# A change to a kernel

A Trainium2 kernel in raw Bass. Each change is traced through the code before it is run; then its result is given, and at the end why.

## The inputs

From the reference program:

~~~python
D_MODEL = 1024
BATCH = 1
SEQ = 512
DEPTH = 2
GRID_W = 64
WIN_ROWS = 8
WIN_COLS = 16
NA_HEADS = 16
NA_HEAD_DIM = D_MODEL // NA_HEADS
DIFF_HEADS = 8
DIFF_HEAD_DIM = D_MODEL // (2 * DIFF_HEADS)
Q_BLOCK = 128
N_BUCKETS = 32
MAX_DISTANCE = 128
N_GROUPS = 4
EXPERTS_PER_GROUP = 4
N_EXPERTS = N_GROUPS * EXPERTS_PER_GROUP
TOP_K_INNER = 2
D_EXPERT = 512
MOE_BLOCK = 256
N_MIXERS = 2
N_NA_LAYERS = (DEPTH + 1) // 2
N_DIFF_LAYERS = DEPTH // 2
RMS_EPS = 1e-6
kernel_name = 'hybrid_natten_diffattn_hmoe_encoder'
_drawn_inputs = setup_inputs
def setup_inputs(seed: int = 0) -> dict:
    key = jax.random.key(seed)
    ks = jax.random.split(key, 26)
    f32 = jnp.float32
    D = D_MODEL
    def nrm(k, shape, scale):
        return jax.random.normal(k, shape, f32) * scale
    return {
        'x': nrm(ks[0], (BATCH, SEQ, D), 1.0),
        'mix_norm_g': 1.0 + nrm(ks[1], (DEPTH, D), 0.02),
        'ffn_norm_g': 1.0 + nrm(ks[2], (DEPTH, D), 0.02),
        'na_w_qkv': nrm(ks[3], (N_NA_LAYERS, D, 3 * D), D ** -0.5),
        'na_w_o': nrm(ks[4], (N_NA_LAYERS, D, D), D ** -0.5),
        'na_q_g': 1.0 + nrm(ks[5], (N_NA_LAYERS, NA_HEAD_DIM), 0.02),
        'na_k_g': 1.0 + nrm(ks[6], (N_NA_LAYERS, NA_HEAD_DIM), 0.02),
        'na_rpb': nrm(ks[7], (N_NA_LAYERS, NA_HEADS, 2 * WIN_ROWS - 1, 2 * WIN_COLS - 1), 0.1),
        'diff_w_qkv': nrm(ks[8], (N_DIFF_LAYERS, D, 3 * D), D ** -0.5),
        'diff_w_o': nrm(ks[9], (N_DIFF_LAYERS, D, D), D ** -0.5),
        'diff_q_g': 1.0 + nrm(ks[10], (N_DIFF_LAYERS, DIFF_HEAD_DIM), 0.02),
        'diff_k_g': 1.0 + nrm(ks[11], (N_DIFF_LAYERS, DIFF_HEAD_DIM), 0.02),
        'diff_lq1': nrm(ks[12], (N_DIFF_LAYERS, DIFF_HEAD_DIM), 0.1),
        'diff_lk1': nrm(ks[13], (N_DIFF_LAYERS, DIFF_HEAD_DIM), 0.1),
        'diff_lq2': nrm(ks[14], (N_DIFF_LAYERS, DIFF_HEAD_DIM), 0.1),
        'diff_lk2': nrm(ks[15], (N_DIFF_LAYERS, DIFF_HEAD_DIM), 0.1),
        'diff_subln_g': 1.0 + nrm(ks[16], (N_DIFF_LAYERS, 2 * DIFF_HEAD_DIM), 0.02),
        'rel_bias': nrm(ks[17], (N_BUCKETS, DIFF_HEADS), 0.1),
        'router_group_w': nrm(ks[18], (DEPTH, D, N_GROUPS), D ** -0.5),
        'router_group_b': nrm(ks[19], (DEPTH, N_GROUPS), 0.01),
        'router_expert_w': nrm(ks[20], (DEPTH, D, N_EXPERTS), D ** -0.5),
        'router_expert_b': nrm(ks[21], (DEPTH, N_EXPERTS), 0.01),
        'moe_w_gate': nrm(ks[22], (DEPTH, N_EXPERTS, D, D_EXPERT), D ** -0.5),
        'moe_w_up': nrm(ks[23], (DEPTH, N_EXPERTS, D, D_EXPERT), D ** -0.5),
        'moe_w_down': nrm(ks[24], (DEPTH, N_EXPERTS, D_EXPERT, D), D_EXPERT ** -0.5),
    }
def setup_inputs(seed=0):
    import zlib
    import numpy as np
    out = dict(_drawn_inputs(seed))
    spreads = {}
    factors = {'na_k_g': 2.792,
     'diff_k_g': 2.886,
     'diff_lq2': 5.484,
     'diff_subln_g': 2.852,
     'router_group_b': 2.847}
    for name, (base, spread) in spreads.items():
        noise = np.random.default_rng([zlib.crc32(name.encode()), seed]).standard_normal(out[name].shape)
        drawn = base * np.exp(spread * noise) if base else spread * noise
        out[name] = __import__('jax').numpy.asarray(drawn.astype(out[name].dtype))
    for name, factor in factors.items():
        out[name] = (out[name] * factor).astype(out[name].dtype)
    return out
~~~

## The kernel

This version passes the check below. Parts that the changes do not touch are left out, as marked.

~~~python
import math
from collections import namedtuple
from contextlib import ExitStack, contextmanager
import numpy as np
import concourse.bass as bass
from concourse import mybir
# ... lines 7 to 12 stand in the diff
D = 1024
SEQ = 512
TT = SEQ // P
KD = D // P
CH = 512
GRID_W = 64
ROWS = SEQ // GRID_W
WIN_ROWS, WIN_COLS = 8, 16
HD = 64
NG = D // HD
PAIRS = NG // 2
DIFF_HEADS = 8
N_BUCKETS, MAX_DISTANCE = 32, 128
N_GROUPS, PER_GROUP = 4, 4
NE = N_GROUPS * PER_GROUP
# ... lines 28 to 30 left out
EPS = 1e-6
# ... lines 32 to 35 left out
BLOCKS = SEQ // P
MORE = BLOCKS - 1
# ... lines 38 to 43 left out
COFF_PAD = 16
TAB_C = 63
TAB_R = TAB_C * ROWS
# ... lines 47 to 62 left out
def constants():
# ... lines 64 to 76 left out
    for n, (q0, k0) in enumerate([(0, 0), (GRID_W - TILE_COLS, GRID_W - 2 * TILE_COLS)]):
# ... lines 78 to 80 left out
        seen = (k[None, :] >= start[:, None]) & (k[None, :] < start[:, None] + WIN_COLS)
# ... lines 82 to 86 left out
class Seen:
# ... lines 88 to 92 left out
    def next(self, name):
        n = self.now(name)
        self.n[name] = self.n.get(name, 0) + 1
        return n
    @contextmanager
    def turns(self, i, times, per):
        start = dict(self.n)
        self.extra = {k: i * v for k, v in per.items()}
        yield
        self.extra = {}
        for k in set(start) | set(self.n) | set(per):
            had = self.n.get(k, 0) - start.get(k, 0)
            assert had == per.get(k, 0), (k, had, per.get(k, 0))
            self.n[k] = start.get(k, 0) + per.get(k, 0) * times
Further = namedtuple("Further", "slots hits rows rows_read xg xT_full xT w w_used up silu hid hT_full hT "
                     "y_full y y_written y_got step one")
def build(nc, x_in, mix_g, ffn_g, na_qkv, na_o, na_qg, na_kg, na_rpb, df_qkv, df_o, df_qg, df_kg,
          lq1, lk1, lq2, lk2, subln_g, rel_bias, rg_w, rg_b, re_w, re_b, w_gate, w_up, w_down,
          const_in, bucket_in, out):
# ... lines 112 to 117 stand in the diff
            return nc.dram_tensor(name, shape, F32, kind="Internal").ap()
        rpb_table = scratch("rpb_table", [2 * NG * ROWS, TAB_R])
        dist_bias = scratch("dist_bias", [DIFF_HEADS, 2 * SEQ])
        h_rows = scratch("h_rows", [SEQ, D])
# ... lines 122 to 136 stand in the diff
        wr = sb("wr", [P, KD, 20])
        br = sb("br", [P, 20])
        ss = sb("ss", [P, TT, 2, NG])
# ... lines 140 to 184 left out
        ident, before, ones, iota, mask = (view(n) for n in ("ident", "before", "ones", "iota", "mask"))
# ... lines 186 to 192 left out
        na_bias = [bias[:, 0], bias[:, 1], spare[:, 0:BIAS_W], spare[:, BIAS_W:2 * BIAS_W]]
        qk_of = [[qkT, spare[:, 2048:3072].rearrange("p (s n) -> p s n", s=2)],
                 [qkT, work[:, 4096:5120].rearrange("p (s n) -> p s n", s=2)]]
# ... lines 196 to 201 stand in the diff
        y_sb = work[:, 3584:4608]
# ... lines 203 to 216 stand in the diff
        const_loaded, param_loaded = sem("const_loaded"), sem("param_loaded")
        x_loaded = [sem(f"x_loaded_{t}") for t in range(TT)]
        x_in_order, gain_loaded, router_loaded = sem("x_in_order"), sem("gain_loaded"), sem("router_loaded")
        squared, rstd_ready, h_ready = sem("squared"), sem("rstd_ready"), sem("h_ready")
# ... lines 221 to 226 stand in the diff
        sq_ready, sq_read, norms_ready = sem("sq_ready"), sem("sq_read"), sem("norms_ready")
        qkv_ready = sem("qkv_ready")
        stage_ready = sem("stage_ready")
        q_full, k_full, oT_full = sem("q_full"), sem("k_full"), sem("oT_full")
        qT_ready, kT_ready, oT_ready = sem("qT_ready"), sem("kT_ready"), sem("oT_ready")
        scores_full, scores_taken = sem("scores_full"), sem("scores_taken")
        pT_full = [sem(f"pT_full_{n}") for n in range(2)]
        pT_taken = [sem(f"pT_taken_{n}") for n in range(2)]
        v_full, v_taken = sem("v_full"), sem("v_taken")
        bias_loaded = [sem(f"bias_loaded_{n}") for n in range(4)]
        bias_masked, max_ready = sem("bias_masked"), sem("max_ready")
        exp_ready, mixed = sem("exp_ready"), sem("mixed")
        o_sq_ready, o_mean_ready = sem("o_sq_ready"), sem("o_mean_ready")
        o_root_ready, o_ready = sem("o_root_ready"), sem("o_ready")
        x_mixed, h_written = sem("x_mixed"), sem("h_written")
        group_shifted, gate_shifted, gate_exps = sem("group_shifted"), sem("gate_shifted"), sem("gate_exps")
        chosen_ready, hits_ready = sem("chosen_ready"), sem("hits_ready")
        rows_ready, over_ready = sem("rows_ready"), sem("over_ready")
        slots_ready, xg_loaded, xT_ready = sem("slots_ready"), sem("xg_loaded"), sem("xT_ready")
        silu_ready, hid_ready = sem("silu_ready"), sem("hid_ready")
        y_written = sem("y_written")
        y_loaded = [sem(f"y_loaded_{t}") for t in range(TT)]
        x_done, out_written = sem("x_done"), sem("out_written")
        mo = [Further(*(sem(f"{name}_{layer}") for name in Further._fields)) for layer in range(2)]
        dve_step, pool_step = sem("dve_step"), sem("pool_step")
        dve_waited, pool_waited = sem("dve_waited"), sem("pool_waited")
        per_layer = [3 + NE, 3 + NE, 2 + NE]
        def qkv_use(layer, s, i):
            return per_layer[s] * layer + 1 + i
        def out_use(layer, s):
            return per_layer[s] * layer + 3
        def expert_use(layer, s, e):
# ... lines 259 to 264 stand in the diff
        def fullest(engine, layer):
            engine.wait_ge(over_ready, layer + 1)
            return engine.value_load(over[0:1, 0:1], min_val=0, max_val=SEQ)
        block = ctx.enter_context(nc.Block())
        @block.sync
        def _(sp):
            def load(s, use, src, k):
                if not (isinstance(use, int) and use == 1):
                    sp.wait_ge(chunk_done[s], use - 1)
                for b in range(2):
                    dst = wring[:, s, b * 2048:(b + 1) * 2048].rearrange("p (k n) -> p k n", k=k // 2)
                    sp.dma_start(dst, src[:, b * (k // 2):(b + 1) * (k // 2), :]).then_inc(w_loaded[s][b], 16)
            def cols(w, c):
                return w.rearrange("(k p) n -> p k n", p=P)[:, :, c * CH:(c + 1) * CH]
            def expert(w, e):
                return w[bass.ds(e, 1)].rearrange("o (k p) n -> p (o k) n", p=P)
            def bias_pair(j):
                for n in range(2):
# ... lines 283 to 285 left out
                    for masked, a, w, first in ((0, 0, 256, 0), (1, 256, 384, -TILE_COLS), (0, 640, 256, -TILE_COLS)):
                        at = (masked * NG + head) * ROWS * TAB_R + (first + COFF_PAD) * ROWS
# ... lines 288 to 351 left out
        def _(pool):
            seen = Seen()
# ... lines 354 to 386 left out
            for masked, (a, z) in enumerate(((0, 2 * WIN_COLS - 1), (WIN_COLS // 2 - 1, WIN_COLS // 2 - 1 + WIN_COLS))):
                for r in range(ROWS):
                    n = masked * ROWS + ROWS - 1 - r
                    at = n % 4 * TAB_R + (COFF_PAD + a) * ROWS
# ... lines 391 to 468 left out
        def _(act):
            seen = Seen()
            def full(b):
                act.wait_ge(bank_full[b], seen.next(bank_full[b]) + 1)
            def read(b, ins):
                ins.then_inc(bank_read[b], 1)
                seen.next(bank_read[b])
            def both(**times):
                return {k: n for b, n in times.items() for k in (bank_full[int(b[1:])], bank_read[int(b[1:])])}
            def load_gain(g):
                act.dma_start(g_bc[:], g.rearrange("(o d) -> o d", o=1).to_broadcast([P, D])).then_inc(gain_loaded, 16)
            def load_router(layer):
                for n, (w, b) in enumerate(((rg_w, rg_b), (re_w, re_b))):
# ... lines 482 to 487 stand in the diff
                        act.wait_ge(*square_ready(t))
# ... lines 489 to 498 stand in the diff
                return bank(b).rearrange("p (t n) -> p t n", t=TT)[:, :, ::-1]
            def copy_qT(layer, j, m):
# ... lines 501 to 503 left out
            def copy_pT(dst, n, count):
                act.wait_ge(pT_full[n], count)
                act.activation(dst, bank((1, 6)[n], dst.shape[-1]), ACT.Copy).then_inc(pT_taken[n], 1)
            def copy_oT(layer, j):
                act.wait_ge(oT_full, j + (PAIRS * layer + 1))
                dst = oT[:, bass.ds(j, 1), :].rearrange("p o n -> p (o n)")
                if layer == 0:
                    act.activation(dst.rearrange("p (r t c) -> p t c r", r=ROWS, t=TT),
                                   tiles_reversed(0).rearrange("p t (c r) -> p t c r", r=ROWS), ACT.Copy
                                   ).then_inc(oT_ready, 1)
                else:
                    act.activation(dst.rearrange("p (t n) -> p t n", t=TT), tiles_reversed(0), ACT.Copy,
                                   scale=gcol[:, 4:5]).then_inc(oT_ready, 1)
            load_gain(mix_g[0])
            load_router(0)
            for layer in range(2):
                norm_and_turn(2 * layer, (lambda t: (x_loaded[t], 16)) if layer == 0 else (lambda t: (x_done, t + 1)))
# ... lines 521 to 526 stand in the diff
                    act.wait_ge(lam_sums, 2)
# ... lines 528 to 533 stand in the diff
                        if t < TT - 1:
                            full(t)
                        else:
                            act.wait_ge(chunk_done[c % 3], qkv_use(layer, c % 3, c // 3))
                        if c < 4:
# ... lines 539 to 544 stand in the diff
                    def copies(j, n, back=False):
                        for t in (0, 2):
                            copy_pT(na_pT[:, n, SCORE_AT[t]:SCORE_AT[t + 1]], 0, j * 4 + (2 * n + t // 2 + 1))
# ... lines 548 to 576 left out
                else:
                    def copy_tile(j, t):
                        copy_pT(df_pT[:, t % 2, :], t % 2, j * 2 + (4 * PAIRS + t // 2 + 1))
                    def step(j, m, first=False, second=False, last=False):
                        for t in range(TT):
# ... lines 582 to 587 left out
                            act.wait_ge(max_ready, j * TT + (NG + t + 1))
# ... lines 589 to 601 left out
                    step(PAIRS - 1, 1, last=True)
                    for t in range(2, TT):
# ... lines 604 to 609 stand in the diff
                act.wait_ge(group_shifted, layer + 1)
                act.activation(g_ex, g_off, ACT.Exp).then_inc(gate_exps, 1)
# ... lines 612 to 615 left out
                def silu_of(e):
                    act.wait_ge(chunk_done[0], expert_use(layer, 0, e))
                    act.activation(silu, bank(0), ACT.Silu).then_inc(silu_ready, 1)
                def results(e):
                    act.wait_ge(y_written, e * 16 + (NE * 16 * layer + 16))
                    full(2)
                    read(2, act.activation(y_sb[:, 0:CH], bank(2), ACT.Copy))
                    act.wait_ge(chunk_done[2], expert_use(layer, 2, e))
                    read(3, act.activation(y_sb[:, CH:D], bank(3), ACT.Copy))
                    act.wait_ge(bank_read[3], seen.now(bank_read[3]))
                    act.dma_start(y_rows[bass.ds(e * P, P)], y_sb).then_inc(y_written, 16)
# ... lines 627 to 641 stand in the diff
                    with act.Fori(0, NE) as e:
                        with act.Fori(0, MORE) as b:
                            q = e * MORE + b
                            act.wait_ge(mo[layer].up, q + 1)
                            act.activation(silu, bank(0), ACT.Silu).then_inc(mo[layer].silu, 1)
                            act.wait_ge(mo[layer].hT_full, q + 1)
                            act.activation(hidT.rearrange("p k n -> p (k n)"), bank(2), ACT.Copy
                                           ).then_inc(mo[layer].hT, 1)
                            act.wait_ge(mo[layer].y_full, q + 1)
                            act.activation(y_sb[:, 0:CH], bank(3), ACT.Copy)
# ... lines 652 to 657 stand in the diff
            def link(ins, step=dve_step):
                ins.then_inc(step, 1)
                dve.wait_ge(step, seen.next(step) + 1)
            def full(b, alone=False):
                dve.wait_ge(bank_full[b], seen.next(bank_full[b]) + 1)
                if alone:
                    dve.sem_inc(dve_waited, 1)
# ... lines 665 to 670 stand in the diff
                    dve.wait_ge(gain_loaded, 16 * (n + 1))
                dve.scalar_tensor_tensor(h[:, t, :], x[:, t, :], rstd[:, t:t + 1], g_bc[:], ALU.mult,
                                         ALU.mult).then_inc(h_ready, 1)
            def copy_kT(layer, j, m):
                dve.wait_ge(k_full, j + (PAIRS * layer + 1))
                dve.tensor_scalar(qk_of[layer][m][:, 1, :], bank(0), gcol[:, 2 * layer + 1:2 * layer + 2], None,
                                  ALU.mult).then_inc(kT_ready, 1)
            def bc(v, n):
                return v.unsqueeze(2).to_broadcast([P, v.shape[1], n])
# ... lines 680 to 685 stand in the diff
                                         lam[:, n:n + 1]).then_inc(lam_sums, 1)
            for n in range(2):
                full(4 + n)
                read(4 + n, dve.tensor_copy(dist_sb[:, n * CH:(n + 1) * CH], psum[0:DIFF_HEADS, 4 + n, :]))
            dve.wait_ge(bank_read[5], seen.now(bank_read[5]))
            dve.sem_inc(dist_built, 1)
            dve.wait_ge(lam_exps, 1)
# ... lines 693 to 707 stand in the diff
                            a, z = SCORE_AT[t], SCORE_AT[t + 1]
                            if t == 0:
# ... lines 710 to 714 left out
                            dve.tensor_tensor_reduce(
                                na_s[:, n, a:z], bank(2 + t, z - a), na_bias[2 * m + n][:, BIAS_AT[t]:BIAS_AT[t] + z - a],
                                1.0, LOWEST, ALU.add, ALU.max, top[:, n, t:t + 1]).then_inc(scores_taken, 1)
                        dve.wait_ge(scores_taken, j * 8 + (4 * n + 4))
                        dve.tensor_scalar(ntop[:, n, :], top[:, n, :], -1.0, None, ALU.mult).then_inc(max_ready, 1)
                    def copies(j, n):
                        for t in (1, 3):
                            a, z = SCORE_AT[t], SCORE_AT[t + 1]
                            dve.wait_ge(pT_full[1], j * 4 + (2 * n + t // 2 + 1))
                            dve.tensor_copy(na_pT[:, n, a:z], bank(6, z - a)).then_inc(pT_taken[1], 1)
# ... lines 725 to 753 left out
                else:
# ... lines 755 to 811 left out
                    step(PAIRS - 1, 1, last=True)
                    mix(PAIRS - 1, 1, TT - 1)
                    o_last(PAIRS - 2)
# ... lines 815 to 823 stand in the diff
                            full(4 + t)
                        else:
                            dve.wait_ge(chunk_done[n], out_use(layer, n))
                        if n == 0:
                            read(4 + t, dve.tensor_tensor(xs, bank(4 + t), xs, ALU.add))
                        else:
                            dve.tensor_tensor(xs, bank(4 + t), xs, ALU.add).then_inc(x_mixed, 1)
# ... lines 831 to 867 left out
                dve.tensor_scalar(tok_row[:], bank(6, NE), float(NO_TOKEN), None, ALU.add).then_inc(rows_ready, 1)
# ... lines 869 to 877 left out
                link(dve.tensor_reduce(g_sum, g_ex, AX_X, ALU.add))
                link(dve.reciprocal(g_top, g_sum))
                link(dve.tensor_scalar(e_den, e_exp, 1.0, None, ALU.add))
# ... lines 881 to 900 stand in the diff
                    dve.wait_ge(slots_ready, layer + 1)
                    link(dve.scalar_tensor_tensor(slot_f, beyond, -1.0, rank_of, ALU.mult, ALU.add), further.step)
                    link(dve.scalar_tensor_tensor(slot_f, first_of, float(MORE), slot_f, ALU.mult, ALU.add), further.step)
                    dve.tensor_scalar(slot_over[:], slot_f.rearrange("p a t -> p (a t)"), float(FAR_ROW - P), None, ALU.add
                                      ).then_inc(further.slots, 1)
                    dve.wait_ge(y_written, 16 * NE * (layer + 1) + 16)
# ... lines 907 to 914 left out
                    dve.wait_ge(further.rows_read, MORE)
                    dve.tensor_scalar(tok_over[:], bank(6, MORE * NE), float(NO_TOKEN), None, ALU.add
                                      ).then_inc(further.rows, 1)
                    with dve.Fori(0, NE) as e:
                        with dve.Fori(0, MORE) as b:
                            q = e * MORE + b
                            dve.wait_ge(further.xT_full, q + 1)
                            dve.tensor_copy(xT[:, 0:4, :].rearrange("p k n -> p (k n)"), bank(4))
                            dve.tensor_copy(xT[:, 4:8, :].rearrange("p k n -> p (k n)"), bank(5)
# ... lines 924 to 929 stand in the diff
                                                  ALU.mult, ALU.add))
                    dve.scalar_tensor_tensor(x[:, t, :], y_got[:, t, 1, :], gate[:, 1, t:t + 1], x[:, t, :],
# ... lines 932 to 939 stand in the diff
            def wait_read(b):
                n = seen.now(bank_read[b])
                if not (isinstance(n, int) and n == 0):
                    pe.wait_ge(bank_read[b], n)
            def fill(b, counted=True):
                wait_read(b)
                if counted:
                    seen.next(bank_read[b])
            def loaded(s, b, use):
                pe.wait_ge(w_loaded[s][b], use * 16)
            def transpose_h(n, t):
                pe.wait_ge(h_ready, TT * n + t + 1)
                for b in range(2):
                    to = 2 * (t % 2) + b
                    fill(to)
                    for k in range(4):
# ... lines 956 to 970 stand in the diff
                    fill(4, counted=False)
                wait_read(2 * (t % 2) + 1)
                for k in range(KD):
                    ins = pe.matmul(psum[:, 4, t * 20:(t + 1) * 20], hT[:, k, t * P:(t + 1) * P], wr[:, k, :],
                                    start=k == 0, stop=k == KD - 1)
                if t == TT - 1:
                    ins.then_inc(bank_full[4], 1)
# ... lines 978 to 988 left out
            def transpose_o():
                four_tiles(0, o_sb).then_inc(oT_full, 1)
            pe.wait_ge(const_loaded, 16)
            for layer in range(2):
                for t in range(TT):
                    transpose_h(2 * layer, t)
                if layer == 0:
                    pe.wait_ge(param_loaded, 16 * N_PARAM)
                    for n in range(2):
                        fill(4 + n)
                        pe.matmul(psum[0:DIFF_HEADS, 4 + n, :], relb, bkt[:, n * CH:(n + 1) * CH], start=True,
                                  stop=True).then_inc(bank_full[4 + n], 1)
                for b in range(8):
# ... lines 1002 to 1008 stand in the diff
                    def scores(j, m, n, tiles, first=False):
                        if n == 0 and 0 in tiles:
                            pe.wait_ge(kT_ready, j + 1)
                        at = n * HD
# ... lines 1013 to 1084 left out
                else:
                    def scores(j, m, t):
# ... lines 1087 to 1089 left out
                        for c in range(2):
                            pe.wait_ge(scores_taken, j * 8 + (8 * PAIRS + 2 * t + c - 3))
                            at = c * HD
# ... lines 1093 to 1150 left out
                    for j in range(PAIRS - 2, PAIRS):
                        pe.wait_ge(o_ready, j + 1)
                        pe.wait_ge(oT_ready, j + PAIRS)
                        transpose_o()
# ... lines 1155 to 1168 stand in the diff
                transpose_h(2 * layer + 1, 3)
                route(layer, 3)
# ... lines 1171 to 1178 left out
                ins.then_inc(bank_full[5], 1)
                pe.wait_ge(hits_ready, 2 * layer + 2)
                fill(6, counted=False)
                for a in range(2):
                    for t in range(TT):
                        ins = pe.matmul(bank(6, NE), hits[a][:, t, :], tok_hot[a][:, t, :],
                                        start=a == 0 and t == 0, stop=a == 1 and t == TT - 1)
# ... lines 1186 to 1204 stand in the diff
                    fill(1)
                    for k in range(KF):
                        ins = pe.transpose(psum[:, 1, k * P:(k + 1) * P], hid[:, k * P:(k + 1) * P], ident)
                    ins.then_inc(bank_full[1], 1)
                def down(e):
                    wait_read(1)
                    use = expert_use(layer, 2, e)
                    for n in range(2):
# ... lines 1213 to 1218 left out
                        ins.then_inc(chunk_done[2] if n else bank_full[2], 1)
                def expert(e, first=False, last=False):
                    pe.wait_ge(xT_ready, e + (NE * layer + 1))
                    up(0, 0, e)
                    up(1, 6, e)
                    if not last:
                        transpose_x(e + 1)
                    if not first:
                        down(e - 1)
                    transpose_hid(e)
# ... lines 1229 to 1235 stand in the diff
                down(NE - 1)
                with pe.If(fullest(pe, layer) > P):
# ... lines 1238 to 1246 left out
                    with pe.Fori(0, NE) as e:
                        with pe.Fori(0, MORE) as b:
                            q = e * MORE + b
                            pe.wait_ge(further.xg, q * 16 + 16)
# ... lines 1251 to 1266 left out
                            for n in range(2):
                                for k in range(KF):
                                    at = k * D + n * CH
# ... lines 1270 to 1289 left out
~~~

## The check

Each version is built for the chip and then run in the instruction-level simulator with its race detector on. The run must end, and the outputs must be finite and agree with the reference within bounds. A version can fail by a data race, a semaphore race, a deadlock, NaN or inf, wrong values, a read of memory that it has not written, or a refusal by the build. The simulator fills memory that was never written with NaN and refuses most reads of bytes that still belong to an earlier tile.

## Change 1, to the kernel above

~~~diff
--- before.py
+++ after.py
@@ -7,6 +7,7 @@
 ALU = mybir.AluOpType
 ACT = mybir.ActivationFunctionType
 F32 = mybir.dt.float32
+F32R = mybir.dt.float32r
 I32 = mybir.dt.int32
 AX_X = mybir.AxisListType.X
 P = 128
@@ -112,6 +113,14 @@
     with ExitStack() as ctx:
         def sb(name, shape, dt=F32):
             return ctx.enter_context(nc.sbuf_tensor(name, shape, dt))
+        twins = {}
+        def sb_with_twin(name, shape):
+            at = -(-nc.sbuf_base // 32) * 32
+            t = sb(name, shape)
+            twins[name] = nc.alloc_sbuf_tensor_at(name + "_rounded", shape, F32R, offset=at)
+            return t
+        def rounded(ap):
+            return bass.AP(twins[ap.tensor.name], ap.offset, ap.ap)
         def sem(name):
             return ctx.enter_context(nc.semaphore(name))
         def scratch(name, shape):
@@ -122,15 +131,15 @@
         y_over = scratch("y_over", [NE * MORE * P, D])
         y_rows = scratch("y_rows", [NE * P, D])
         x = sb("x", [P, TT, D])
-        wring = sb("wring", [P, 3, KD * CH])
-        qkv = sb("qkv", [P, TT, 3 * D])
-        hT = sb("hT", [P, KD, SEQ])
+        wring = sb_with_twin("wring", [P, 3, KD * CH])
+        qkv = sb_with_twin("qkv", [P, TT, 3 * D])
+        hT = sb_with_twin("hT", [P, KD, SEQ])
         oT = hT
-        h = sb("h", [P, TT, D])
-        work = sb("work", [P, 5120])
+        h = sb_with_twin("h", [P, TT, D])
+        work = sb_with_twin("work", [P, 5120])
         bias = sb("bias", [P, 2, BIAS_W])
         stage = sb("stage", [P, 2, TT, P])
-        qkT = sb("qkT", [P, 2, SEQ])
+        qkT = sb_with_twin("qkT", [P, 2, SEQ])
         o_sb = sb("o_sb", [P, TT, P])
         g_bc = sb("g_bc", [P, D])
         cst = sb("cst", [P, CONST_W])
@@ -196,6 +205,7 @@
         sq = work[:, 0:1024].rearrange("p (u n) -> p u n", u=2)
         xg = work[:, 0:1024]
         xT = work[:, 1024:2048].rearrange("p (k n) -> p k n", k=KD)
+        xT_low = qkT[:].rearrange("p a n -> p (a n)").rearrange("p (k n) -> p k n", k=KD)
         silu = work[:, 2048:2560]
         hid = work[:, 2560:3072]
         hidT = work[:, 3072:3584].rearrange("p (k n) -> p k n", k=KF)
@@ -203,14 +213,16 @@
         hits = [o_sb[:], stage[:, 0]]
         flat = qkv[:].rearrange("p t n -> p (t n)")
         y_got = flat[:, 0:8 * D].rearrange("p (t a n) -> p t a n", t=TT, a=2)
+        w_up_hi = flat[:, 0:2 * KD * CH].rearrange("p (s n) -> p s n", s=2)
         w_over = flat[:, 0:3 * KD * CH].rearrange("p (s n) -> p s n", s=3)
         table = qkv[0:NG, :, D:D + 4 * TAB_R]
-        rpb_sb = work[0:NG, 1024:1024 + 465].rearrange("p (r c) -> p r c", r=2 * WIN_ROWS - 1)
-        bkt = work[0:N_BUCKETS, 1536:1536 + 2 * SEQ]
-        dist_sb = work[0:DIFF_HEADS, 2560:2560 + 2 * SEQ]
-        relb = work[0:N_BUCKETS, 3584:3584 + DIFF_HEADS]
-        lvec = work[:, 3600:3600 + 4 * HD].rearrange("p (a n) -> p a n", a=4)
-        lprod = work[:, 3856:3856 + 2 * HD].rearrange("p (a n) -> p a n", a=2)
+        flat_bias = bias[:].rearrange("p a n -> p (a n)")
+        bkt = flat_bias[0:N_BUCKETS, 0:2 * SEQ]
+        rpb_sb = flat_bias[0:NG, 1024:1024 + 465].rearrange("p (r c) -> p r c", r=2 * WIN_ROWS - 1)
+        relb = flat_bias[0:N_BUCKETS, 1504:1504 + DIFF_HEADS]
+        lvec = flat_bias[:, 1520:1520 + 4 * HD].rearrange("p (a n) -> p a n", a=4)
+        lprod = o_sb[:, 0:2, 0:HD]
+        dist_sb = qkT[0:DIFF_HEADS].rearrange("p a n -> p (a n)")
         psum = ctx.enter_context(nc.psum_tensor("psum", [P, 8, CH], F32))
         def bank(b, w=CH):
             return psum[:, b, 0:w]
@@ -221,6 +233,10 @@
         lam_sums, lam_exps, gains_scaled = sem("lam_sums"), sem("lam_exps"), sem("gains_scaled")
         dist_built, table_written = sem("dist_built"), sem("table_written")
         w_loaded = [[sem(f"w_loaded_{s}{b}") for b in range(2)] for s in range(3)]
+        w_hi_ready, w_split, half_done = sem("w_hi_ready"), sem("w_split"), sem("half_done")
+        up_hi_ready, up_split = sem("up_hi_ready"), sem("up_split")
+        x_turned, xT_hi_ready = sem("x_turned"), sem("xT_hi_ready")
+        hT_hi_ready, oT_hi_ready, oT_split = sem("hT_hi_ready"), sem("oT_hi_ready"), sem("oT_split")
         chunk_done = [sem(f"chunk_done_{s}") for s in range(3)]
         bank_full = [sem(f"bank_full_{b}") for b in range(8)]
         bank_read = [sem(f"bank_read_{b}") for b in range(8)]
@@ -259,6 +275,12 @@
             return e + (per_layer[s] * (layer + 1) - NE + 1)
         def w_cols(s):
             return wring[:, s, :].rearrange("p (k n) -> p k n", k=KD)
+        w_hi = work[:, 1024:5120].rearrange("p (b n) -> p b n", b=2)
+        h_tiles = h[:].rearrange("p t (k n) -> p t k n", k=KD)
+        def half_chunk(s, b):
+            return wring[:, s, b * 2048:(b + 1) * 2048]
+        def chunk_of(layer, c):
+            return (c % 3, qkv_use(layer, c % 3, c // 3)) if c < 6 else (c - 6, out_use(layer, c - 6))
         def w_rows(s):
             return wring[:, s, :].rearrange("p (k n) -> p k n", k=KF)
         qkv_w, out_w = [na_qkv[0], df_qkv[0]], [na_o[0], df_o[0]]
@@ -482,6 +504,16 @@
                     a, z = ((0, 4), (4, 20))[n]
                     act.dma_start(wr[:, :, a:z], w[layer].rearrange("(k p) n -> p k n", p=P)).then_inc(router_loaded, 16)
                     act.dma_start(br[:, a:z], b[layer:layer + 1, :].to_broadcast([P, z - a])).then_inc(router_loaded, 16)
+            def w_high(layer, c, b):
+                s, use = chunk_of(layer, c)
+                act.wait_ge(w_loaded[s][b], use * 16)
+                if c:
+                    last = chunk_of(layer, c - 1)
+                    if b == 0:
+                        act.wait_ge(half_done, 8 * layer + c)
+                    else:
+                        act.wait_ge(chunk_done[last[0]], last[1])
+                act.activation(rounded(w_hi[:, b]), half_chunk(s, b), ACT.Copy).then_inc(w_hi_ready, 1)
             def norm_and_turn(n, square_ready, write=False):
                 for t in range(TT + 1):
                     if t < TT:
@@ -489,10 +521,14 @@
                         act.activation(h[:, t, :], x[:, t, :], ACT.Square, accum_out=sumsq[:, t:t + 1]).then_inc(squared, 1)
                     for u in {0: (), TT: (TT - 2, TT - 1)}.get(t, (t - 2,) if t > 1 else ()):
                         for b in range(2):
-                            full(2 * (u % 2) + b)
-                            read(2 * (u % 2) + b, act.activation(
-                                hT[:, 4 * b:4 * b + 4, u * P:(u + 1) * P],
-                                bank(2 * (u % 2) + b).rearrange("p (k n) -> p k n", k=4), ACT.Copy))
+                            at = 2 * (u % 2) + b
+                            full(at)
+                            dst, src = hT[:, 4 * b:4 * b + 4, u * P:(u + 1) * P], bank(at).rearrange("p (k n) -> p k n", k=4)
+                            if write:
+                                read(at, act.activation(dst, src, ACT.Copy))
+                            else:
+                                act.activation(rounded(dst), src, ACT.Copy).then_inc(hT_hi_ready, 1)
+                                seen.next(bank_read[at])
                         if write:
                             act.dma_start(h_rows[u * P:(u + 1) * P], h[:, u, :]).then_inc(h_written, 16)
             def tiles_reversed(b):
@@ -521,6 +557,8 @@
                 act.wait_ge(h_ready, TT * (2 * layer + 1))
                 load_gain(ffn_g[layer])
                 if layer == 0:
+                    w_high(0, 0, 0)
+                    w_high(0, 0, 1)
                     act.wait_ge(param_loaded, 16 * N_PARAM)
                     for n, f in ((0, HD ** -0.5), (2, HD ** -0.5), (4, 1.0 - LAMBDA_INIT)):
                         act.activation(gcol[:, n:n + 1], gcol[:, n:n + 1], ACT.Copy, scale=f).then_inc(gains_scaled, 1)
@@ -528,6 +566,8 @@
                     act.activation(lam[:, 2:4], lam[:, 0:2], ACT.Exp).then_inc(lam_exps, 1)
                     act.wait_ge(gains_scaled, 3)
                 for c in range(6):
+                    if c < 5:
+                        w_high(layer, c + 1, 0)
                     if layer == 0 and c == 2:
                         act.wait_ge(table_written, 48)
                     for t in range(TT):
@@ -539,6 +579,8 @@
                             act.wait_ge(sq_read, 16 * layer + 4 * c + t + 1)
                             act.activation(sq[:, t % 2, :], bank(t), ACT.Square).then_inc(sq_ready, 1)
                         read(t, act.activation(qkv[:, t, c * CH:(c + 1) * CH], bank(t), ACT.Copy))
+                    if c < 5:
+                        w_high(layer, c + 1, 1)
                 act.wait_ge(bank_read[3], seen.now(bank_read[3]))
                 act.sem_inc(qkv_ready, 1)
                 if layer == 0:
@@ -604,6 +646,15 @@
                         copy_tile(PAIRS - 1, t)
                     copy_oT(1, PAIRS - 2)
                     copy_oT(1, PAIRS - 1)
+                act.wait_ge(oT_ready, PAIRS * (layer + 1))
+                for t in range(TT):
+                    act.activation(rounded(h_tiles[:, t]), oT[:, :, t * P:(t + 1) * P], ACT.Copy
+                                   ).then_inc(oT_hi_ready, 1)
+                    if t == 0:
+                        w_high(layer, 6, 0)
+                w_high(layer, 6, 1)
+                w_high(layer, 7, 0)
+                w_high(layer, 7, 1)
                 norm_and_turn(2 * layer + 1, lambda t: (x_mixed, TT * layer + t + 1), write=True)
                 if layer == 0:
                     load_gain(mix_g[1])
@@ -627,15 +678,35 @@
                 def copy_hidT():
                     full(1)
                     read(1, act.activation(hidT.rearrange("p k n -> p (k n)"), bank(1), ACT.Copy))
+                def up_high(s, e):
+                    for b in range(2):
+                        act.wait_ge(w_loaded[s][b], (e + (per_layer[s] * (layer + 1) - NE + 1)) * 16)
+                        act.activation(rounded(w_up_hi[:, s, b * 2048:(b + 1) * 2048]), half_chunk(s, b), ACT.Copy
+                                       ).then_inc(up_hi_ready, 1)
+                def xT_high(e):
+                    for b in range(2):
+                        act.wait_ge(x_turned, e * 2 + (2 * NE * layer + b + 1))
+                        act.activation(rounded(xT[:, 4 * b:4 * b + 4, :].rearrange("p k n -> p (k n)")), bank(4 + b),
+                                       ACT.Copy).then_inc(xT_hi_ready, 1)
+                def expert(e, first=False, last=False):
+                    silu_of(e)
+                    if not last:
+                        up_high(0, e + 1)
+                        xT_high(e + 1)
+                        up_high(1, e + 1)
+                    if not first:
+                        results(e - 1)
+                    copy_hidT()
                 if layer == 0:
                     act.sem_inc(y_written, 16)
-                silu_of(0)
-                copy_hidT()
+                up_high(0, 0)
+                xT_high(0)
+                up_high(1, 0)
+                expert(0, first=True)
                 per = both(b1=1, b2=1) | {bank_read[3]: 1}
-                with act.Fori(0, NE - 1) as i, seen.turns(i, NE - 1, per):
-                    silu_of(i + 1)
-                    results(i)
-                    copy_hidT()
+                with act.Fori(0, NE - 2) as i, seen.turns(i, NE - 2, per):
+                    expert(i + 1)
+                expert(NE - 1, last=True)
                 results(NE - 1)
                 with act.If(fullest(act, layer) > P):
                     act.sem_inc(mo[layer].y_written, 16)
@@ -652,6 +723,11 @@
                             act.activation(y_sb[:, CH:D], bank(7), ACT.Copy).then_inc(mo[layer].y, 1)
                             act.wait_ge(mo[layer].y, q + 1)
                             act.dma_start(y_over[bass.ds(q * P, P)], y_sb).then_inc(mo[layer].y_written, 16)
+                    act.wait_ge(mo[layer].y_written, 16 * NE * MORE + 16)
+                if layer == 0:
+                    act.wait_ge(y_written, 16 * NE + 16)
+                    w_high(1, 0, 0)
+                    w_high(1, 0, 1)
         @block.vector
         def _(dve):
             seen = Seen()
@@ -665,6 +741,17 @@
             def read(b, ins):
                 ins.then_inc(bank_read[b], 1)
                 seen.next(bank_read[b])
+            def w_low(layer, c, b):
+                s, _ = chunk_of(layer, c)
+                dve.wait_ge(w_hi_ready, 16 * layer + 2 * c + b + 1)
+                dve.tensor_tensor(rounded(half_chunk(s, b)), half_chunk(s, b), w_hi[:, b], ALU.subtract
+                                  ).then_inc(w_split, 1)
+            def hT_low(layer, t):
+                for b in range(2):
+                    at = 2 * (t % 2) + b
+                    dve.wait_ge(hT_hi_ready, 8 * layer + 2 * t + b + 1)
+                    dve.tensor_tensor(rounded(h_tiles[:, t, 4 * b:4 * b + 4]), bank(at).rearrange("p (k n) -> p k n", k=4),
+                                      hT[:, 4 * b:4 * b + 4, t * P:(t + 1) * P], ALU.subtract).then_inc(bank_read[at], 1)
             def norm(n, t):
                 dve.wait_ge(rstd_ready, TT * n + t + 1)
                 if t == 0:
@@ -680,6 +767,12 @@
             dve.sem_inc(sq_read, 2)
             for t in range(TT):
                 norm(0, t)
+                if t > 1:
+                    hT_low(0, t - 2)
+            hT_low(0, 2)
+            hT_low(0, 3)
+            w_low(0, 0, 0)
+            w_low(0, 0, 1)
             dve.wait_ge(param_loaded, 16 * N_PARAM)
             for n in range(2):
                 dve.tensor_tensor_reduce(lprod[:, n], lvec[:, 2 * n], lvec[:, 2 * n + 1], 1.0, 0.0, ALU.mult, ALU.add,
@@ -693,15 +786,20 @@
             link(dve.tensor_tensor(negl, lam[:, 3:4], lam[:, 2:3], ALU.subtract))
             link(dve.tensor_scalar(negl, negl, -LAMBDA_INIT, None, ALU.add))
             for layer in range(2):
-                for c in range(4):
-                    for t in range(TT):
+                for c in range(6):
+                    if c < 5:
+                        w_low(layer, c + 1, 0)
+                    for t in range(TT if c < 4 else 0):
                         dve.wait_ge(sq_ready, 16 * layer + 4 * c + t + 1)
                         dve.tensor_reduce(ss[:, t].rearrange("p s g -> p (s g)")[:, 8 * c:8 * c + 8],
                                           sq[:, t % 2, :].rearrange("p (g d) -> p g d", g=8), AX_X, ALU.add
                                           ).then_inc(sq_read, 1)
-                dve.wait_ge(sq_read, 2 + 16 * (layer + 1))
-                flat_ss = ss[:].rearrange("p t s g -> p (t s g)")
-                dve.tensor_scalar(flat_ss, flat_ss, 1.0 / HD, EPS, ALU.mult, ALU.add).then_inc(norms_ready, 1)
+                    if c < 5:
+                        w_low(layer, c + 1, 1)
+                    if c == 3:
+                        dve.wait_ge(sq_read, 2 + 16 * (layer + 1))
+                        flat_ss = ss[:].rearrange("p t s g -> p (t s g)")
+                        dve.tensor_scalar(flat_ss, flat_ss, 1.0 / HD, EPS, ALU.mult, ALU.add).then_inc(norms_ready, 1)
                 if layer == 0:
                     def scores(j, m, n, first):
                         for t in range(TT):
@@ -815,9 +913,19 @@
                     o_first(PAIRS - 1, 1)
                     o_mean(PAIRS - 1)
                     o_last(PAIRS - 1)
+                for t in range(TT):
+                    tile = oT[:, :, t * P:(t + 1) * P]
+                    dve.wait_ge(oT_hi_ready, TT * layer + t + 1)
+                    dve.tensor_tensor(rounded(tile), tile, h_tiles[:, t], ALU.subtract).then_inc(oT_split, 1)
+                    if t == 0:
+                        w_low(layer, 6, 0)
+                w_low(layer, 6, 1)
+                w_low(layer, 7, 0)
                 if layer == 0:
                     dve.wait_ge(x_in_order, 16)
                 for n in range(2):
+                    if n:
+                        w_low(layer, 7, 1)
                     for t in range(TT):
                         xs = x[:, t, n * CH:(n + 1) * CH]
                         if t < TT - 1:
@@ -881,20 +989,31 @@
                 link(dve.reciprocal(e_den, e_den))
                 link(dve.tensor_tensor(gate[:, 0], g_top, e_den, ALU.mult))
                 link(dve.tensor_tensor(gate[:, 1], gate[:, 0], e_exp, ALU.mult))
-                def copy_xT():
-                    full(4)
-                    read(4, dve.tensor_copy(xT[:, 0:4, :].rearrange("p k n -> p (k n)"), bank(4)))
-                    full(5)
-                    dve.tensor_copy(xT[:, 4:8, :].rearrange("p k n -> p (k n)"), bank(5)).then_inc(xT_ready, 1)
+                def up_low(s, b, e):
+                    dve.wait_ge(up_hi_ready, e * 4 + (4 * NE * layer + 2 * s + b + 1))
+                    dve.tensor_tensor(rounded(half_chunk(s, b)), half_chunk(s, b), w_up_hi[:, s, b * 2048:(b + 1) * 2048],
+                                      ALU.subtract).then_inc(up_split, 1)
+                def xT_lower(e):
+                    for b in range(2):
+                        dve.wait_ge(xT_hi_ready, e * 2 + (2 * NE * layer + b + 1))
+                        ins = dve.tensor_tensor(rounded(xT_low[:, 4 * b:4 * b + 4, :].rearrange("p k n -> p (k n)")),
+                                                bank(4 + b), xT[:, 4 * b:4 * b + 4, :].rearrange("p k n -> p (k n)"),
+                                                ALU.subtract)
+                    ins.then_inc(xT_ready, 1)
                 def hidden(e):
                     dve.wait_ge(silu_ready, e + (NE * layer + 1))
                     dve.wait_ge(chunk_done[1], expert_use(layer, 1, e))
                     dve.tensor_tensor(hid, silu, bank(6), ALU.mult).then_inc(hid_ready, 1)
-                copy_xT()
-                per = {bank_full[4]: 1, bank_full[5]: 1, bank_read[4]: 1}
-                with dve.Fori(0, NE - 1) as i, seen.turns(i, NE - 1, per):
-                    hidden(i)
-                    copy_xT()
+                def next_expert(e, before_hidden=lambda: None):
+                    up_low(0, 0, e)
+                    before_hidden()
+                    up_low(0, 1, e)
+                    xT_lower(e)
+                    up_low(1, 0, e)
+                    up_low(1, 1, e)
+                next_expert(0)
+                with dve.Fori(0, NE - 1) as i:
+                    next_expert(i + 1, lambda: hidden(i))
                 hidden(NE - 1)
                 with dve.If(fullest(dve, layer) > P):
                     further = mo[layer]
@@ -924,6 +1043,9 @@
                                             ).then_inc(further.xT, 1)
                             dve.wait_ge(further.silu, q + 1)
                             dve.tensor_tensor(hid, silu, bank(1), ALU.mult).then_inc(further.hid, 1)
+                if layer == 0:
+                    w_low(1, 0, 0)
+                    w_low(1, 0, 1)
                 for t in range(TT):
                     dve.wait_ge(y_loaded[t], 32 * (layer + 1))
                     link(dve.scalar_tensor_tensor(x[:, t, :], y_got[:, t, 0, :], gate[:, 0, t:t + 1], x[:, t, :],
@@ -932,8 +1054,12 @@
                                              ALU.mult, ALU.add).then_inc(x_done, 1)
                     if layer == 0 and t:
                         norm(2, t - 1)
+                    if layer == 0 and t > 1:
+                        hT_low(1, t - 2)
                 if layer == 0:
                     norm(2, TT - 1)
+                    hT_low(1, TT - 2)
+                    hT_low(1, TT - 1)
         @block.tensor
         def _(pe):
             seen = Seen()
@@ -956,15 +1082,30 @@
                         at = (4 * b + k) * P
                         ins = pe.transpose(psum[:, to, k * P:(k + 1) * P], h[:, t, at:at + P], ident)
                     ins.then_inc(bank_full[to], 1)
-            def project(s, use, lhs, b0, tiles=range(TT)):
-                for t in tiles:
-                    fill(b0 + t, counted=not (b0 == 4 and s == 1))
-                    for k in range(KD):
-                        if t == 0 and k % 4 == 0:
-                            loaded(s, k // 4, use)
-                        ins = pe.matmul(bank(b0 + t), lhs[:, k, t * P:(t + 1) * P], w_cols(s)[:, k, :],
-                                        start=k == 0, stop=k == KD - 1)
+            def project_half(layer, c, s, b, t, b0, counted=True):
+                out_proj = isinstance(c, int) and c >= 6
+                if b == 0:
+                    fill(b0 + t, counted=counted)
+                if t == 0:
+                    pe.wait_ge(w_split, c * 2 + (16 * layer + b + 1))
+                if out_proj and b == 0:
+                    pe.wait_ge(oT_split, TT * layer + t + 1)
+                low = half_chunk(s, b).rearrange("p (k n) -> p k n", k=4)
+                high = w_hi[:, b].rearrange("p (k n) -> p k n", k=4)
+                for k in range(4):
+                    turned, lying = hT[:, 4 * b + k, t * P:(t + 1) * P], h_tiles[:, t, 4 * b + k]
+                    hi, lo = (lying, turned) if out_proj else (turned, lying)
+                    for n, (l, r) in enumerate(((hi, high), (hi, low), (lo, high))):
+                        ins = pe.matmul(bank(b0 + t), rounded(l), rounded(r[:, k, :]),
+                                        start=b == 0 and k == 0 and n == 0, stop=b == 1 and k == 3 and n == 2)
+                if b == 0 and t == TT - 1:
+                    ins.then_inc(half_done, 1)
+                if b == 1:
                     ins.then_inc(chunk_done[s] if t == TT - 1 else bank_full[b0 + t], 1)
+            def project(layer, c, s, b0):
+                for b in range(2):
+                    for t in range(TT):
+                        project_half(layer, c, s, b, t, b0)
             def route(layer, t):
                 if t == 0:
                     pe.wait_ge(router_loaded, 64 * (layer + 1))
@@ -1002,7 +1143,7 @@
                     wait_read(b)
                 with pe.Fori(0, 2) as i, seen.turns(i, 2, {bank_read[b]: 3 for b in range(4)}):
                     for s in range(3):
-                        project(s, qkv_use(layer, s, i), hT, 0)
+                        project(layer, i * 3 + s, s, 0)
                 for b in range(8):
                     wait_read(b)
                 if layer == 0:
@@ -1155,14 +1296,16 @@
                 pe.wait_ge(scores_taken, 8 * PAIRS * (layer + 1))
                 pe.wait_ge(v_taken, PAIRS * (layer + 1))
                 pe.wait_ge(oT_ready, PAIRS * (layer + 1))
-                project(0, out_use(layer, 0), oT, 4)
-                project(1, out_use(layer, 1), oT, 4, (0, 1))
+                project(layer, 6, 0, 4)
+                for t in range(TT):
+                    project_half(layer, 7, 1, 0, t, 4, counted=False)
+                for t in range(3):
+                    project_half(layer, 7, 1, 1, t, 4)
                 transpose_h(2 * layer + 1, 0)
-                project(1, out_use(layer, 1), oT, 4, (2,))
+                project_half(layer, 7, 1, 1, 3, 4)
                 pe.wait_ge(x_mixed, TT * layer + 1)
                 route(layer, 0)
                 transpose_h(2 * layer + 1, 1)
-                project(1, out_use(layer, 1), oT, 4, (3,))
                 route(layer, 1)
                 transpose_h(2 * layer + 1, 2)
                 route(layer, 2)
@@ -1186,19 +1329,20 @@
                 ins.then_inc(bank_full[6], 1)
                 def transpose_x(e):
                     pe.wait_ge(xg_loaded, e * 16 + (NE * 16 * layer + 16))
-                    for b in (4, 5):
-                        fill(b, counted=b == 4)
+                    for b in range(2):
                         for k in range(4):
-                            at = ((b - 4) * 4 + k) * P
-                            ins = pe.transpose(psum[:, b, k * P:(k + 1) * P], xg[:, at:at + P], ident)
-                        ins.then_inc(bank_full[b], 1)
+                            at = (b * 4 + k) * P
+                            ins = pe.transpose(psum[:, 4 + b, k * P:(k + 1) * P], xg[:, at:at + P], ident)
+                        ins.then_inc(x_turned, 1)
                 def up(s, b, e):
-                    use = expert_use(layer, s, e)
                     fill(b, counted=False)
+                    high = w_up_hi[:, s].rearrange("p (k n) -> p k n", k=KD)
                     for k in range(KD):
                         if k % 4 == 0:
-                            loaded(s, k // 4, use)
-                        ins = pe.matmul(bank(b), xT[:, k, :], w_cols(s)[:, k, :], start=k == 0, stop=k == KD - 1)
+                            pe.wait_ge(up_split, e * 4 + (4 * NE * layer + 2 * s + k // 4 + 1))
+                        for n, (l, r) in enumerate(((xT, high), (xT, w_cols(s)), (xT_low, high))):
+                            ins = pe.matmul(bank(b), rounded(l[:, k, :]), rounded(r[:, k, :]),
+                                            start=k == 0 and n == 0, stop=k == KD - 1 and n == 2)
                     ins.then_inc(chunk_done[s], 1)
                 def transpose_hid(e):
                     pe.wait_ge(hid_ready, e + (NE * layer + 1))
@@ -1229,7 +1373,7 @@
                 pe.wait_ge(rows_ready, layer + 1)
                 transpose_x(0)
                 expert(0, first=True)
-                per = {bank_read[1]: 1, bank_read[2]: 1, bank_read[3]: 1, bank_read[4]: 1}
+                per = {bank_read[1]: 1, bank_read[2]: 1, bank_read[3]: 1}
                 with pe.Fori(0, NE - 2) as i, seen.turns(i, NE - 2, per):
                     expert(i + 1)
                 expert(NE - 1, last=True)
~~~

### Trace

1. Hunks in order.
- `F32R`; `sb_with_twin`/`rounded`: a float32r alias for wring, qkv, hT, h, work, qkT.
- Views: `xT_low` on qkT, `w_up_hi` on flat qkv [0:8192], parameters moved from work to bias, `lprod` to o_sb, `dist_sb` to qkT.
- New semaphores; `w_hi` = work[1024:5120]; `h_tiles`.
- ACT: `w_high`, high half of hT, of oT, of expert weights and of xT; expert loop re-cut.
- DVE: `w_low`, `hT_low`, oT low, `up_low`, `xT_lower`; loops re-cut.
- PE: `project_half` with three products; tail of the output projection reordered; `transpose_x` without bank_full/bank_read; `up` with three products.

2. Operands. Each matmul pair is rounded on both sides: hT/h, `w_hi`/wring, xT/qkT, `w_up_hi`/wring. Every high half is written through `rounded(...)` by ACT and every low half through `rounded(...)` by DVE, into a tensor that has a twin. The DVE subtractions take at most one PSUM input. Outputs are 512 fp32 columns, one bank. GpSimd gets no PSUM operand. Legal as printed; how the twin allocator advances is not shown.

3. Moved parameters. BIAS_W is 256+384+256 = 896, so flat bias has 1792 columns; lvec ends at 1776, rpb_sb at 1489, relb starts at 1504. No overlap. `dist_sb` in qkT: 1024 columns. Its scratch DMA appears to be covered by `table_written, 48`, which ACT waits for at c=2 before qT copies exist. The bias-pair loads that overwrite the parameters are issued in left-out lines.

4. w_hi counts. Sixteen increments a layer, two per chunk. `w_high(layer, c, 0)` waits `half_done >= 8*layer + c`: PE increments once per chunk after half 0 of tile 3, so chunk c-1 no longer reads w_hi[0]. Half 1 waits chunk_done of chunk c-1. c=1: half_done 1; c=6: 6; c=7: 7; layer 1 c=1: 9. `w_low` waits 16*layer+2c+b+1, PE the same number on w_split. The slot is reloaded only after chunk_done, which follows the last reader.

5. Does the qkv loop block? ACT in trip c first needs half 0 of chunk c, which needs banks read in trip c-1 and w_split(c,0), made from ACT's trip c-1 work. DVE's trip c does w_low(c+1,0), squares, w_low(c+1,1), the same order as ACT. c=4 and 5 have no squares on either side. At c=2 ACT waits for the table after w_high(3,0); nothing printed for the table depends on that trip. PE's `project` passes c = i*3+s, not an int, so out_proj is False. Bank reads are still 3 per turn on banks 0-3. No cycle.

6. hT split. ACT writes hT and counts bank_read locally; DVE's `hT_low` makes the real increment after reading the same bank. ACT and DVE are ordered by hT_hi_ready, so the bank is not read by both at once. Low goes into h[:, t] after PE has transposed it. PE passes `for b in range(8): wait_read(b)` before projecting, so all four tiles are split. Trip t=2: norm(0,2), then hT_low(0,0); ACT squares tile 2, then turns tile 0. It closes.

7. Question: does anything write h while PE reads the low halves through chunk 5? Formerly h was free once the transposes were read; now it lives until the projection ends. `na_bias` and `qk_of` use `spare`, at least 3072 columns, whose definition is left out, as are the sync lines that load bias pairs into it. If spare lies on h and a pair were loaded on table_written alone, PE reads would race. No printed line shows this or excludes it; no finding, but it stays the open risk.

8. Output projection. ACT waits oT_ready for all pairs, puts high in h_tiles, DVE leaves low in hT, and PE waits oT_split per tile. `hi, lo = (lying, turned)` matches. Order on ACT and DVE: tile 0, w(6,0), tiles 1-3, w(6,1), w(7,0). ACT then does w(7,1), waiting chunk_done[0] of chunk 6; DVE mixes n=0, then w_low(7,1). PE chunk 7 half 0 needs the n=0 reads, half 1 needs that split. Closes.

9. Tail: PE issues tiles 0-2 of chunk 7, transpose_h 0, then tile 3. transpose_h 0 needs DVE's norm 0. The old order needed norm 0 with only tiles 0 and 1 projected, so the unchanged DVE order must supply it by then; tile 3 late is harmless. Square of tile t into h waits x_mixed t+1, after all reads of h_tiles[t]. The Trainium skill's TensorE page says matmuls complete in program order. Router bank 4 still waits x_mixed. Closes.

10. Experts. PE(e): xT_ready(e), up 0, up 1, transpose_x(e+1). Banks 4 and 5 are safe to overwrite since xT_ready(e) follows both ACT and DVE reads. ACT's xT_high(e+1) waits x_turned 2(e+1)+b+1 (plus 32 in layer 1), after up(1,e), so xT and w_up_hi[1] are free. w_up_hi[0] waits chunk_done[0] through silu_of(e). DVE runs hidden(e) before xT_lower(e+1), so PE cannot refill bank 6, nor ACT silu, early. Split counts 4e+2s+b+1 agree on all three engines.

11. Trips: ACT expert 0 has no results; loop experts 1..14 give results 0..13; expert 15 gives result 14; result 15 follows. Per trip bank 1 once, bank 2 once, bank_read[3] once: the constant is right. In expert 1 PE's down(0) follows transpose_x(2), while ACT has already issued xT_high(2) and up_high(1,2) before results(0). hid(1) needs only up_low(0,0,2), already available. No cycle. Removed bank_full[4]/[5] waits go with their increments in DVE and PE; the pool's xg wait is left out.

12. Layer change. ACT waits y_written 16*16+16 = 272, reached with the initial 16, before w_high(1,0,*) covers y_sb and xT. Use is 20, so the reload needs chunk_done[0] = 19 = 3+16. DVE w_low(1,0) precedes the x sums, and ACT made its half before norm_and_turn(2). y_got overlaps w_up_hi, but a gather of finished rows follows all up reads. The overflow branch loads w_over on that memory too, from left-out lines; mean load is 1024/16 = 64 a slot against 128, so it is unlikely to be entered.

13. Weighing. Counts, bank order and aliasing close in all printed lines. Three products keep the error near fp32. The riskiest new access is the low half in h during the qkv projection; its producer side closes with `wait_read(b)`, while the possible bias load into spare remains unseen. The forecast is a pass; a data race there would be the first failure.

Verdict before the run: it passes the check (chance of passing: 64 in 100).

### Result

The version read memory that it had not written, or went out of bounds.

~~~text
RuntimeError: Attempt to read data for sbuf tensor hT (id: 11) accessed memory that's potentially conflicting with
  - hT_rounded_51 (line 120, 
~~~

## Why change 1 failed

Another version passed the same check. Against the failing version:

~~~diff
--- before.py
+++ after.py
@@ -121,6 +121,8 @@
             return t
         def rounded(ap):
             return bass.AP(twins[ap.tensor.name], ap.offset, ap.ap)
+        def read_rounded(ap):
+            return rounded(ap).bitcast(F32)
         def sem(name):
             return ctx.enter_context(nc.semaphore(name))
         def scratch(name, shape):
@@ -744,14 +746,14 @@
             def w_low(layer, c, b):
                 s, _ = chunk_of(layer, c)
                 dve.wait_ge(w_hi_ready, 16 * layer + 2 * c + b + 1)
-                dve.tensor_tensor(rounded(half_chunk(s, b)), half_chunk(s, b), w_hi[:, b], ALU.subtract
+                dve.tensor_tensor(rounded(half_chunk(s, b)), half_chunk(s, b), read_rounded(w_hi[:, b]), ALU.subtract
                                   ).then_inc(w_split, 1)
             def hT_low(layer, t):
                 for b in range(2):
                     at = 2 * (t % 2) + b
                     dve.wait_ge(hT_hi_ready, 8 * layer + 2 * t + b + 1)
                     dve.tensor_tensor(rounded(h_tiles[:, t, 4 * b:4 * b + 4]), bank(at).rearrange("p (k n) -> p k n", k=4),
-                                      hT[:, 4 * b:4 * b + 4, t * P:(t + 1) * P], ALU.subtract).then_inc(bank_read[at], 1)
+                                      read_rounded(hT[:, 4 * b:4 * b + 4, t * P:(t + 1) * P]), ALU.subtract).then_inc(bank_read[at], 1)
             def norm(n, t):
                 dve.wait_ge(rstd_ready, TT * n + t + 1)
                 if t == 0:
@@ -916,7 +918,7 @@
                 for t in range(TT):
                     tile = oT[:, :, t * P:(t + 1) * P]
                     dve.wait_ge(oT_hi_ready, TT * layer + t + 1)
-                    dve.tensor_tensor(rounded(tile), tile, h_tiles[:, t], ALU.subtract).then_inc(oT_split, 1)
+                    dve.tensor_tensor(rounded(tile), tile, read_rounded(h_tiles[:, t]), ALU.subtract).then_inc(oT_split, 1)
                     if t == 0:
                         w_low(layer, 6, 0)
                 w_low(layer, 6, 1)
@@ -991,13 +993,14 @@
                 link(dve.tensor_tensor(gate[:, 1], gate[:, 0], e_exp, ALU.mult))
                 def up_low(s, b, e):
                     dve.wait_ge(up_hi_ready, e * 4 + (4 * NE * layer + 2 * s + b + 1))
-                    dve.tensor_tensor(rounded(half_chunk(s, b)), half_chunk(s, b), w_up_hi[:, s, b * 2048:(b + 1) * 2048],
+                    dve.tensor_tensor(rounded(half_chunk(s, b)), half_chunk(s, b),
+                                      read_rounded(w_up_hi[:, s, b * 2048:(b + 1) * 2048]),
                                       ALU.subtract).then_inc(up_split, 1)
                 def xT_lower(e):
                     for b in range(2):
                         dve.wait_ge(xT_hi_ready, e * 2 + (2 * NE * layer + b + 1))
                         ins = dve.tensor_tensor(rounded(xT_low[:, 4 * b:4 * b + 4, :].rearrange("p k n -> p (k n)")),
-                                                bank(4 + b), xT[:, 4 * b:4 * b + 4, :].rearrange("p k n -> p (k n)"),
+                                                bank(4 + b), read_rounded(xT[:, 4 * b:4 * b + 4, :].rearrange("p k n -> p (k n)")),
                                                 ALU.subtract)
                     ins.then_inc(xT_ready, 1)
                 def hidden(e):
~~~

The first faulting read is likely the one in `hT_low(0, 0)`; the message names `hT` and `hT_rounded`, but the printed part does not give the instruction. ACT writes tile 0's high half with `act.activation(rounded(dst), src, ACT.Copy).then_inc(hT_hi_ready, 1)`, under the twin that `alloc_sbuf_tensor_at` places over hT. DVE waits for `hT_hi_ready`, then subtracts `hT[:, 4 * b:4 * b + 4, t * P:(t + 1) * P]` under the plain name.

The order is sound, but the checker gives the bytes to the name that last wrote them and refuses most reads under the other. That rule comes from the message, together with the check's own statement about bytes that belong to an earlier tile.

`read_rounded` names the twin and bitcasts it back to `F32`: same address, pattern and dtype as the old operand. It is used for `hT` in `hT_low` and for `w_hi`, `h_tiles`, `w_up_hi` and `xT` in the other subtractions. The plain `half_chunk(s, b)` and `tile` operands stay, since in the printed lines the load's `sp.dma_start(dst, ...)` last wrote the half chunk under `wring`, and `copy_oT` last wrote `tile` under `oT`, which is `hT`.

The repair satisfies the checker without altering the data flow. The Trainium skill's SBUF page gives an operand as one start address with steps and counts, so a chip would see the same ordered read: only the checker objects. A chip was not run.

The trace in hindsight. Step 6 went wrong. It traced `hT_low` through `hT_hi_ready` and the PSUM bank, then closed, without asking under which name the SBUF operand `hT[:, 4 * b:4 * b + 4, t * P:(t + 1) * P]` is read. Step 2 had already recorded that every high half is written through `rounded(...)`, and looked at legality only.

Setting ACT's `rounded(dst)` beside DVE's plain `hT[...]` shows two tensor names over the same bytes, and the check says that most reads of bytes that still belong to an earlier tile are refused. The same mismatch stood in `w_low`, the output-projection subtraction, `up_low` and `xT_lower`, so steps 4, 8 and 10 passed it as well. Step 13's statement that aliasing closes is false.

The recounted semaphore values hold: `half_done` 9 for layer 1, c=1, `y_written` 272 and `chunk_done[0]` 19. The open risk of step 7, a bias load over h, is untouched by the repair, and the passing run reported no race there.

To carry over. When a change lays a second tensor over the same SBUF bytes, list for each read the name that last wrote those bytes and the name that reads them; a semaphore between the two does not satisfy this checker.
